# A change to a kernel

A Trainium2 kernel in Tile. Each change is traced through the code before it is run; then its result is given, and at the end why.

## The inputs

From the reference program:

~~~python
D_MODEL = 2048
BATCH = 1
SEQ = 512
DEPTH = 2
CHUNK = 64
N_MIXERS = 2
Q_BLOCK = 128
MLA_HEADS = 16
QK_NOPE = 128
QK_ROPE = 64
V_HEAD = 128
Q_LORA = 512
KV_LORA = 512
ROPE_THETA = 10000.0
MLA_QK = QK_NOPE + QK_ROPE
MLA_WIDTH = MLA_HEADS * V_HEAD
MLA_IN = Q_LORA + KV_LORA + QK_ROPE + MLA_WIDTH
ML_HEADS = 8
ML_QK = 128
ML_V = 256
ML_QK_WIDTH = ML_HEADS * ML_QK
ML_WIDTH = ML_HEADS * ML_V
CONV_W = 4
ML_IN = 2 * ML_QK_WIDTH + 2 * ML_WIDTH + 2 * ML_HEADS + ML_WIDTH
ALPHA = (2 * DEPTH) ** 0.25
BETA = (8 * DEPTH) ** -0.25
EPS = 1e-6
kernel_name = 'hybrid_mla_mlstm_deepnorm'
_drawn_inputs = setup_inputs
def setup_inputs(seed: int = 0) -> dict:
    key = jax.random.key(seed)
    ks = jax.random.split(key, 20)
    n_a = (DEPTH + N_MIXERS - 1) // N_MIXERS
    n_b = DEPTH // N_MIXERS
    def nrm(k, shape, scale):
        return jax.random.normal(k, shape, jnp.float32) * scale
    x = nrm(ks[0], (BATCH, SEQ, D_MODEL), 1.0)
    offsets = jax.random.randint(ks[1], (BATCH, 1), 0, 4096, dtype=jnp.int32)
    positions = offsets + jnp.arange(SEQ, dtype=jnp.int32)[None, :]
    mla_w_in = nrm(ks[2], (n_a, D_MODEL, MLA_IN), D_MODEL ** -0.5)
    mla_q_norm = 1.0 + nrm(ks[3], (n_a, Q_LORA), 0.02)
    mla_w_qb = nrm(ks[4], (n_a, Q_LORA, MLA_HEADS * MLA_QK), Q_LORA ** -0.5)
    mla_kv_norm = 1.0 + nrm(ks[5], (n_a, KV_LORA), 0.02)
    mla_w_kvb = nrm(ks[6], (n_a, KV_LORA, MLA_HEADS * (QK_NOPE + V_HEAD)), KV_LORA ** -0.5)
    mla_w_out = nrm(ks[7], (n_a, MLA_WIDTH, D_MODEL), BETA * MLA_WIDTH ** -0.5)
    ml_w_in = nrm(ks[8], (n_b, D_MODEL, ML_IN), D_MODEL ** -0.5)
    ml_conv_w = nrm(ks[9], (n_b, CONV_W, 2 * ML_QK_WIDTH), CONV_W ** -0.5)
    ml_conv_b = nrm(ks[10], (n_b, 2 * ML_QK_WIDTH), 0.02)
    i_bias = nrm(ks[11], (n_b, ML_HEADS), 0.1)
    f_bias = jnp.linspace(3.0, 6.0, ML_HEADS, dtype=jnp.float32)[None, :] + nrm(ks[12], (n_b, ML_HEADS), 0.1)
    ml_gate_b = jnp.concatenate([i_bias, f_bias], axis=-1)
    ml_head_norm = 1.0 + nrm(ks[13], (n_b, ML_WIDTH), 0.02)
    ml_w_out = nrm(ks[14], (n_b, ML_WIDTH, D_MODEL), BETA * ML_WIDTH ** -0.5)
    ln_w = 1.0 + nrm(ks[15], (DEPTH, D_MODEL), 0.02)
    ln_b = nrm(ks[16], (DEPTH, D_MODEL), 0.02)
    return {'x': x, 'positions': positions,
            'mla_w_in': mla_w_in, 'mla_q_norm': mla_q_norm, 'mla_w_qb': mla_w_qb,
            'mla_kv_norm': mla_kv_norm, 'mla_w_kvb': mla_w_kvb, 'mla_w_out': mla_w_out,
            'ml_w_in': ml_w_in, 'ml_conv_w': ml_conv_w, 'ml_conv_b': ml_conv_b,
            'ml_gate_b': ml_gate_b, 'ml_head_norm': ml_head_norm, 'ml_w_out': ml_w_out,
            'ln_w': ln_w, 'ln_b': ln_b}
def setup_inputs(seed=0):
    import zlib
    import numpy as np
    out = dict(_drawn_inputs(seed))
    spreads = {}
    factors = {'mla_q_norm': 8.0, 'mla_kv_norm': 8.0, 'ml_conv_b': 8.0, 'ml_head_norm': 8.0}
    for name, (base, spread) in spreads.items():
        noise = np.random.default_rng([zlib.crc32(name.encode()), seed]).standard_normal(out[name].shape)
        drawn = base * np.exp(spread * noise) if base else spread * noise
        out[name] = __import__('jax').numpy.asarray(drawn.astype(out[name].dtype))
    for name, factor in factors.items():
        out[name] = (out[name] * factor).astype(out[name].dtype)
    return out
~~~

## The kernel

This version passes the check below.

~~~python
import math
from contextlib import ExitStack
import concourse.bass as bass
import concourse.tile as tile
from concourse import mybir
from concourse._compat import with_exitstack
from concourse.masks import make_identity
F32 = mybir.dt.float32
F32R = mybir.dt.float32r
I32 = mybir.dt.int32
AF = mybir.ActivationFunctionType
ALU = mybir.AluOpType
AX = mybir.AxisListType
P = 128
D_MODEL = 2048
SEQ = 512
KT = D_MODEL // P
NTB = SEQ // P
EPS = 1e-6
ALPHA = 4.0 ** 0.25
H0 = 16
NOPE = 128
ROPE = 64
LORA = 512
QK = NOPE + ROPE
Z0 = 2 * LORA + ROPE
H1 = 8
DK = 128
DV = 256
O_K = H1 * DK
O_V = 2 * H1 * DK
O_O = O_V + H1 * DV
O_G = O_O + H1 * DV
O_Z = O_G + 2 * H1
N_H, N_V, N_T, N_E, N_E2 = 54, 12, 14, 3, 3
N_RAW, N_HL = 3, 3
POOL1 = 10 ** 9
POOL2 = 10 ** 9
LAST = 5
FX = 1.0
FY = 0.8
MAGIC = 12582912.0
TWO_PI = 2.0 * math.pi
def _pieces(value, bits):
    out = []
    for b in bits:
        e = math.floor(math.log2(value)) - b + 1
        p = math.floor(value / 2.0 ** e) * 2.0 ** e
        out.append(p)
        value -= p
    return out + [value]
class Task:
    def __init__(self, gen, ready):
        self.gen, self.ready, self.done, self.free = gen, ready, False, False
class Ahead:
    def __init__(self, makers, ahead):
        self.makers, self.ahead, self.items = makers, ahead, []
    def __len__(self):
        return len(self.makers)
    def __getitem__(self, i):
        while len(self.items) < min(i + 1 + self.ahead, len(self.makers)):
            self.items.append(self.makers[len(self.items)]())
        return self.items[i]
class Kern:
    def __init__(self, ctx, tc):
        self.tc, self.nc = tc, tc.nc
        pool = lambda name, **kw: ctx.enter_context(tc.tile_pool(name=name, bufs=1, **kw))
        self.const = pool("const")
        self.wp = pool("wp")
        self.sb = pool("sb")
        self.psp = pool("psp", space=bass.MemoryType.PSUM)
        self.dram = pool("dram", space=bass.MemoryType.DRAM)
        self.n = 0
        self.clk = 0.0
        self.order = None
        self.units, self.pool_every = 0, 10 ** 9
        self.width = 2
        self.queue, self.active = [], []
    def add(self, gen, delay=0.0):
        t = Task(gen, self.clk + delay)
        self.queue.append(t)
        return t
    def start(self, gen):
        t = Task(gen, self.clk)
        t.free = True
        self.active.append(t)
        self._run(t)
        return t
    def _run(self, t):
        try:
            t.ready = next(t.gen) + self.clk
        except StopIteration:
            t.done = True
            self.active.remove(t)
    def tick(self):
        while True:
            while self.queue and sum(not t.free for t in self.active) < self.width and self.queue[0].ready <= self.clk:
                self.active.append(self.queue.pop(0))
            due = [t for t in self.active if t.ready <= self.clk]
            if not due:
                return
            self._run(min(due, key=lambda t: t.ready))
    def finish(self, t):
        while not t.done:
            if t not in self.active and sum(not a.free for a in self.active) < self.width:
                self.active.append(self.queue.pop(0))
                continue
            self._run(t if t in self.active else self.active[0])
    def name(self, s):
        self.n += 1
        return f"{s}{self.n}"
    def h(self, dt=F32):
        return self.sb.tile([P, SEQ], dt, tag="h", bufs=N_H, name=self.name("h"))
    def v(self, dt=F32):
        return self.sb.tile([P, 516], dt, tag="v", bufs=N_V, name=self.name("v"))
    def t(self, dt=F32):
        return self.sb.tile([P, SEQ], dt, tag="t", bufs=N_T, name=self.name("t"))
    def e(self, dt=F32):
        return self.sb.tile([P, SEQ], dt, tag="e", bufs=N_E, name=self.name("e"))
    def e2(self):
        return self.sb.tile([P, 256], F32, tag="e2", bufs=N_E2, name=self.name("e2"))
    def acc(self):
        return self.psp.tile([P, SEQ], F32, tag="acc", bufs=4, name=self.name("acc"))
    def ps(self):
        return self.psp.tile([P, SEQ], F32, tag="ps", bufs=4, name=self.name("ps"))
    def small(self, w=1, bufs=8):
        return self.const.tile([P, w], F32, tag=f"s{w}", bufs=bufs, name=self.name("s"))
    def behind(self, ins, after):
        for i, a in zip(ins, after):
            self.tc.add_manual_dep(i.ins, a.ins.name, mybir.DependencyInfo(mybir.DependencyClass.NoSync, mybir.DependencyReason.DATA),
                                   reason="issue order")
    def split(self, src, hi, lo, pool=False):
        a = self.nc.scalar.copy(hi, src)
        b = (self.nc.gpsimd if pool else self.nc.vector).tensor_tensor(lo, src, hi.bitcast(F32), op=ALU.subtract)
        return a, b
    def weights(self, src):
        shape = list(src.shape)
        n = math.prod(shape[1:])
        raw = self.wp.tile([P, 1024], F32, tag="raw", bufs=N_RAW, name=self.name("raw"))
        hi = self.wp.tile([P, 1024], F32R, tag="whi", bufs=N_HL, name=self.name("whi"))
        lo = self.wp.tile([P, 1024], F32R, tag="wlo", bufs=N_HL, name=self.name("wlo"))
        if len(shape) == 3:
            view = lambda a: a[:, :n].rearrange("p (k c) -> p k c", k=shape[1])
            self.nc.sync.dma_start(view(raw), src)
        else:
            view = lambda a: a[:, :n].rearrange("p (k h c) -> p k h c", k=shape[1], h=shape[2])
            r = view(raw)
            for k in range(shape[1]):
                self.nc.sync.dma_start(r[:, k], src[:, k])
        self.units += 1
        ins = self.split(raw[:, :n], hi[:, :n], lo[:, :n], self.units % self.pool_every == 0)
        if self.order is not None:
            self.behind(ins, self.order)
        return view(hi), view(lo)
    def mm(self, out, lhsT, rhs, start, stop):
        self.nc.tensor.matmul(out, lhsT, rhs, start=start, stop=stop)
        self.clk += math.prod(rhs.shape[1:]) / 2400.0
    def mm3(self, out, a, b, start, stop):
        self.mm(out, a[0], b[0], start, False)
        self.mm(out, a[0], b[1], False, False)
        self.mm(out, a[1], b[0], False, stop)
    def gemm_b(self, w, row0, col0, x, ncol=2, kts=4):
        nk = len(x)
        out = [self.acc() for _ in range(ncol)]
        for k0 in range(0, nk, kts):
            src = w[row0 + k0 * P : row0 + (k0 + kts) * P, col0 : col0 + ncol * P]
            wh, wl = self.weights(src.rearrange("(k p) c -> p k c", p=P))
            for j in range(ncol):
                js = slice(j * P, (j + 1) * P)
                for k in range(kts):
                    kk = k0 + k
                    self.mm3(out[j], (wh[:, k, js], wl[:, k, js]), x[kk], kk == 0, kk == nk - 1)
                    if k % 2:
                        self.tick()
        return out
    def gemm_a(self, w, col0, x, toks, last=1):
        nk = len(x)
        out = {tb: self.acc() for tb in toks}
        units = []
        for k0 in range(0, nk, 2):
            src = w[k0 * P : (k0 + 2) * P, col0 : col0 + 512]
            src = src.rearrange("(k p) c -> p k c", p=P)
            if nk - 2 * last <= k0 < nk - 2 * N_HL:
                raw = self.wp.tile([P, 1024], F32, tag="raw", bufs=N_RAW, name=self.name("raw"))
                raw = raw.rearrange("p (k c) -> p k c", k=2)
                self.nc.sync.dma_start(raw, src)
                wk = [(self.h(F32R), self.h(F32R)) for _ in range(2)]
                for k in range(2):
                    self.split(raw[:, k], *wk[k])
            else:
                wh, wl = self.weights(src)
                wk = [(wh[:, k], wl[:, k]) for k in range(2)]
            units += [(k0 + k, x[k0 + k], wk[k]) for k in range(2)]
            if nk - 2 * last <= k0 < nk - 2:
                continue
            for i, tb in enumerate(toks):
                s = slice(tb * P, (tb + 1) * P)
                for kk, (xh, xl), wk in units:
                    self.mm3(out[tb], (xh[:, s], xl[:, s]), wk, kk == 0, kk == nk - 1)
                self.tick()
            units = []
        return out
    def rsqrt_small(self, a, w=1):
        nc = self.nc
        y = self.small(w)
        nc.gpsimd.tensor_tensor(y, a, self.mhalf[:, :w], op=ALU.pow)
        return self.newton(y, a, self.small(w), nc.vector)
    def newton(self, y, a, t, eng):
        eng.tensor_tensor(t, y, y, op=ALU.mult)
        eng.tensor_tensor(t, t, a, op=ALU.mult)
        eng.tensor_scalar(t, t, -0.5, 1.5, ALU.mult, ALU.add)
        eng.tensor_tensor(y, y, t, op=ALU.mult)
        return y
    def constants(self):
        nc = self.nc
        c = self.const
        self.ident = c.tile([P, P], F32, name="ident")
        make_identity(nc, self.ident)
        self.ones = c.tile([P, P], F32, name="ones")
        nc.gpsimd.memset(self.ones, 1.0)
        self.mhalf = c.tile([P, 4], F32, name="mhalf")
        nc.gpsimd.memset(self.mhalf, -0.5)
        self.half_pi = c.tile([P, 1], F32, name="half_pi")
        nc.gpsimd.memset(self.half_pi, math.pi / 2)
        warm = c.tile([P, 1], F32, name="warm")
        nc.scalar.copy(warm, self.half_pi)
    def params(self, rope_c, q_norm, kv_norm, conv_w, conv_b, head_norm, gate_b, ln_w, ln_b):
        nc = self.nc
        c = self.const
        self.rope_c = c.tile([P, 2], F32, name="rope_c")
        nc.gpsimd.dma_start(self.rope_c, rope_c)
        rows = self.e()
        loads = [(conv_w[0].rearrange("j (c p) -> (j c) p", p=P), 64), (conv_b[0].rearrange("(c p) -> c p", p=P), 16),
                 (head_norm[0].rearrange("(c p) -> c p", p=P), 16), (ln_w[0].rearrange("(c p) -> c p", p=P), 16),
                 (ln_b[0].rearrange("(c p) -> c p", p=P), 16)]
        r0 = 0
        for src, n in loads:
            nc.gpsimd.dma_start(rows[r0 : r0 + n, 0:P], src)
            r0 += n
        nc.gpsimd.dma_start(rows[0:4, P : 2 * P], q_norm[0].rearrange("(c p) -> c p", p=P))
        nc.gpsimd.dma_start(rows[4:8, P : 2 * P], kv_norm[0].rearrange("(c p) -> c p", p=P))
        tp = self.ps()
        nc.tensor.transpose(tp[:, 0:P], rows[:, 0:P], self.ident)
        nc.tensor.transpose(tp[:, P : P + 8], rows[0:8, P : 2 * P], self.ident[0:8, 0:8])
        par = c.tile([P, P + 8], F32, name="par")
        nc.vector.tensor_copy(par, tp[:, : P + 8])
        self.conv_w = lambda j, ct: par[:, j * 16 + ct : j * 16 + ct + 1]
        self.conv_b = lambda ct: par[:, 64 + ct : 65 + ct]
        self.head_norm = lambda vt: par[:, 80 + vt : 81 + vt]
        self.lnw0 = lambda kt: par[:, 96 + kt : 97 + kt]
        self.lnb0 = lambda kt: par[:, 112 + kt : 113 + kt]
        self.q_norm = lambda j: par[:, 128 + j : 129 + j]
        self.kv_norm = lambda j: par[:, 132 + j : 133 + j]
        self.gate_b = c.tile([P, 1], F32, name="gate_b")
        nc.gpsimd.dma_start(self.gate_b[64:72, :], gate_b[0, 0:H1].rearrange("(h o) -> h o", o=1))
        nc.gpsimd.dma_start(self.gate_b[96:104, :], gate_b[0, H1 : 2 * H1].rearrange("(h o) -> h o", o=1))
    def rope_tables(self, positions):
        nc, V = self.nc, self.nc.vector
        pi = self.e(I32)
        nc.gpsimd.dma_start(pi, positions[0:1, :].broadcast_to([P, SEQ]))
        x, q, cos, sin = self.e(), self.e(), self.v()[:, :SEQ], self.v()[:, :SEQ]
        V.tensor_copy(x, pi)
        V.tensor_scalar(x, x, self.rope_c[:, 0:1], None, ALU.mult)
        big = _pieces(TWO_PI * 4096.0, (12, 12))
        two = _pieces(TWO_PI, (12, 12))
        q1 = self.e()
        def rounded(out, scale):
            V.tensor_scalar(out, x, scale, MAGIC, ALU.mult, ALU.add)
            V.tensor_scalar(out, out, MAGIC, None, ALU.subtract)
        def less(k, c):
            V.scalar_tensor_tensor(x, k, -c, x, op0=ALU.mult, op1=ALU.add)
        rounded(q1, 1.0 / (TWO_PI * 4096.0))
        less(q1, big[0])
        less(q1, big[1])
        rounded(q, 1.0 / TWO_PI)
        for c in two:
            less(q, c)
        less(q1, big[2])
        V.tensor_scalar(x, x, 3.1415925, -3.1415925, ALU.min, ALU.max)
        nc.scalar.activation(sin, x, AF.Sin, scale=self.rope_c[:, 1:2])
        V.scalar_tensor_tensor(q, x, -1.0, x, op0=ALU.mult, op1=ALU.max)
        nc.scalar.activation(cos, q, AF.Sin, bias=self.half_pi[:, 0:1], scale=-1.0)
        self.cos, self.sin = cos, sin
    def rope(self, src, n, use):
        nc = self.nc
        a, b, s = self.e(), self.e(), self.e()
        nc.vector.tensor_tensor(b[:n], src, self.sin[:n], op=ALU.mult)
        for r in range(0, n, 32):
            nc.gpsimd.dma_start(s[r ^ 32 : (r ^ 32) + 32], b[r : r + 32])
        nc.vector.tensor_tensor(a[:n], src, self.cos[:n], op=ALU.mult)
        yield 7.0
        nc.vector.tensor_tensor(a[:n], a[:n], s[:n], op=ALU.add)
        use(a)
    def load_x(self, x):
        nc = self.nc
        def get(kt):
            st = self.t()
            s3 = st.rearrange("p (b c) -> p b c", c=P)
            nc.sync.dma_start(s3, x[0, :, kt * P : (kt + 1) * P].rearrange("(b p) c -> p b c", p=P))
            tp = self.ps()
            for tb in range(NTB):
                nc.tensor.transpose(tp[:, tb * P : (tb + 1) * P], s3[:, tb], self.ident)
            hi, lo = self.h(F32R), self.h(F32R)
            self.order = self.split(tp, hi, lo)
            return hi, lo
        return get
    def rmsnorm_t(self, psums, w, alloc, out):
        nc = self.nc
        c = [self.t() for _ in range(4)]
        for j in range(4):
            nc.scalar.copy(c[j], psums[j])
        s = None
        for j in range(4):
            sq = self.e()
            nc.scalar.activation(sq, c[j], AF.Square)
            if s is not None:
                nc.vector.tensor_tensor(sq, sq, s, op=ALU.add)
            s = sq
        yield 12.0
        tot = self.ps()
        self.mm(tot, self.ones, s, True, True)
        a, y = self.e(), self.e()
        nc.vector.tensor_scalar(a, tot, 1.0 / LORA, EPS, ALU.mult, ALU.add)
        nc.scalar.sqrt(y, a)
        nc.vector.reciprocal(y, y)
        self.newton(y, a, self.e(), nc.vector)
        for j in range(4):
            nc.vector.scalar_tensor_tensor(c[j], c[j], w(j), y, op0=ALU.mult, op1=ALU.mult)
            hi, lo = alloc(), alloc()
            self.split(c[j], hi, lo)
            out.append((hi, lo))
    def mla(self, x, positions, w_in, w_qb, w_kvb, load_params):
        nc = self.nc
        get = self.load_x(x)
        xT = []
        def lora(col0, first):
            ps = [self.acc() for _ in range(4)]
            for k0 in range(0, KT, 2):
                wk = []
                for n in (1, 1) if first and k0 == 0 else (2,):
                    while first and len(xT) < min(k0 + len(wk) + (1 if k0 == 0 else 2), KT):
                        xT.append(get(len(xT)))
                    src = w_in[(k0 + len(wk)) * P : (k0 + len(wk) + n) * P, col0 : col0 + LORA]
                    wh, wl = self.weights(src.rearrange("(k p) c -> p k c", p=P))
                    wk += [(wh[:, k], wl[:, k]) for k in range(n)]
                while first and len(xT) < min(k0 + 4, KT):
                    xT.append(get(len(xT)))
                steps = [(j, k) for j in range(4) for k in range(2)]
                if first and k0 < KT - 2:
                    steps.sort(key=lambda a: a[1])
                for j, k in steps:
                    js = slice(j * P, (j + 1) * P)
                    self.mm3(ps[j], (wk[k][0][:, js], wk[k][1][:, js]), xT[k0 + k], k0 + k == 0, k0 + k == KT - 1)
                self.tick()
            return ps
        ckv, cq = [], []
        c_ps = lora(LORA, True)
        self.order = None
        load_params()
        norms = [self.add(self.rmsnorm_t(c_ps, self.kv_norm, lambda: self.v(F32R)[:, :SEQ], ckv))]
        c_ps = lora(0, False)
        norms.append(self.add(self.rmsnorm_t(c_ps, self.q_norm, lambda: self.h(F32R), cq)))
        self.rope_tables(positions)
        raw = self.wp.tile([P, 1024], F32, tag="raw", bufs=N_RAW, name="kr_raw")
        nc.sync.dma_start(raw.rearrange("p (k c) -> p k c", c=ROPE),
                          w_in[:, 2 * LORA : Z0].rearrange("(k p) c -> p k c", p=P))
        kr_ps = self.acc()
        r3 = raw.rearrange("p (k c) -> p k c", c=ROPE)
        for half in range(2):
            wt = self.wp.tile([P, 1024], F32R, tag="whi", bufs=N_HL, name=f"kr_w{half}")
            w3 = wt.rearrange("p (k c) -> p k c", c=P)
            src = r3[:, half * 8 : half * 8 + 8]
            self.split(src, w3[:, :, 0:ROPE], w3[:, :, ROPE:P])
            for k in range(8):
                kk = half * 8 + k
                self.mm(kr_ps, w3[:, k], xT[kk][0], kk == 0, False)
                self.mm(kr_ps, w3[:, k], xT[kk][1], False, kk == KT - 1)
        kr = self.e()
        nc.scalar.copy(kr[0:ROPE], kr_ps[ROPE:P])
        nc.vector.tensor_tensor(kr[0:ROPE], kr_ps[0:ROPE], kr[0:ROPE], op=ALU.add)
        krh, krl = self.v(F32R)[:, :SEQ], self.v(F32R)[:, :SEQ]
        def k_stack(r):
            nc.scalar.copy(krh[0:ROPE], r[0:ROPE])
            nc.scalar.copy(krh[ROPE:P], r[0:ROPE])
            nc.vector.tensor_tensor(krl[0:ROPE], r[0:ROPE], krh[0:ROPE].bitcast(F32), op=ALU.subtract)
            nc.vector.tensor_tensor(krl[ROPE:P], r[0:ROPE], krh[0:ROPE].bitcast(F32), op=ALU.subtract)
        norms.append(self.start(self.rope(kr[0:ROPE], ROPE, k_stack)))
        g = []
        for p in range(KT // 2):
            for ps in self.gemm_b(w_in, 0, Z0 + 256 * p, xT):
                sz = self.h()
                nc.scalar.activation(sz, ps, AF.Silu)
                g.append(sz)
        for t in norms:
            self.finish(t)
        qv = w_qb.rearrange("(k p) (h c) -> p k h c", p=P, c=QK)
        kv = w_kvb.rearrange("(k p) (h c) -> p k h c", p=P, c=2 * NOPE)
        for grp in range(H0 // 4):
            hs = slice(4 * grp, 4 * grp + 4)
            v_ps = [self.acc() for _ in range(NTB)]
            for k0 in range(0, 4, 2):
                wh, wl = self.weights(kv[:, k0 : k0 + 2, hs, NOPE:])
                for k in range(2):
                    ch, cl = ckv[k0 + k]
                    w2 = (wh[:, k].rearrange("p h c -> p (h c)"), wl[:, k].rearrange("p h c -> p (h c)"))
                    for tb in range(NTB):
                        s = slice(tb * P, (tb + 1) * P)
                        self.mm3(v_ps[tb], (ch[:, s], cl[:, s]), w2, k0 + k == 0, k0 + k == 3)
                        if tb % 2:
                            self.tick()
            vt = []
            for tb in range(NTB):
                hi, lo = self.h(F32R), self.h(F32R)
                self.split(v_ps[tb], hi, lo)
                vt.append((hi, lo))
            for pair in range(2):
                ps2 = slice(4 * grp + 2 * pair, 4 * grp + 2 * pair + 2)
                def project(view, c):
                    out = [self.acc() for _ in range(2)]
                    wh, wl = self.weights(view)
                    for j in range(2):
                        for k in range(4):
                            self.mm3(out[j], (wh[:, k, j], wl[:, k, j]), c[k], k == 0, k == 3)
                            if k % 2:
                                self.tick()
                    res = []
                    for j in range(2):
                        hi, lo = self.h(F32R), self.h(F32R)
                        self.split(out[j], hi, lo)
                        res.append((hi, lo))
                    return res
                kt = project(kv[:, :, ps2, 0:NOPE], ckv)
                qt = project(qv[:, :, ps2, 0:NOPE], cq)
                wh, wl = self.weights(qv[:, :, ps2, NOPE:QK])
                wh, wl = (w.rearrange("p k h c -> p k (h c)") for w in (wh, wl))
                r_ps = self.acc()
                for k in range(4):
                    self.mm3(r_ps, (wh[:, k], wl[:, k]), cq[k], k == 0, k == 3)
                self.tick()
                qr = [self.h(F32R), self.h(F32R)]
                def q_stack(r, qr=qr):
                    for j in range(2):
                        a, b = slice(64 * j, 64 * j + 64), slice(64 - 64 * j, 128 - 64 * j)
                        nc.scalar.copy(qr[j][a], r[a])
                        nc.vector.tensor_tensor(qr[j][b], r[a], qr[j][a].bitcast(F32), op=ALU.subtract)
                rot = self.start(self.rope(r_ps, P, q_stack))
                for j in range(2):
                    hh = 2 * pair + j
                    vs = [(hi[:, hh * P : (hh + 1) * P], lo[:, hh * P : (hh + 1) * P]) for hi, lo in vt]
                    i = 4 * grp + hh
                    g[i] = g[i], self.add(self.attend(qt[j], kt[j], qr[j], (krh, krl), vs, g[i], rot))
        return g
    def attend(self, q, k, qr, kr, vs, g, rot):
        nc = self.nc
        scale = QK ** -0.5
        while not rot.done:
            yield 1.0
        yield 1.5
        big, mid, low = self.t(), self.t(), self.t()
        pt = [mid[:, 384:512], low[:, 0:256], mid[:, 0:384], big]
        for bi in range(NTB):
            n = (bi + 1) * P
            qs = slice(bi * P, (bi + 1) * P)
            s = self.ps()
            self.mm3(s[:, :n], (q[0][:, qs], q[1][:, qs]), (k[0][:, :n], k[1][:, :n]), True, False)
            self.mm(s[:, :n], qr[:, qs], kr[0][:, :n], False, False)
            self.mm(s[:, :n], qr[:, qs], kr[1][:, :n], False, True)
            nc.vector.memset(s[0:64, n - 64 : n], -3.0e38)
            m, b, tot, r = (self.small() for _ in range(4))
            nc.vector.tensor_reduce(m, s[:, :n], AX.X, ALU.max, negate=True)
            nc.vector.tensor_scalar(b, m, scale, None, ALU.mult)
            nc.scalar.activation(pt[bi], s[:, :n], AF.Exp, bias=b, scale=scale, accum_out=tot)
            nc.vector.reciprocal(r, tot)
            nc.vector.tensor_scalar(pt[bi], pt[bi], r, None, ALU.mult)
            yield 1.0 if bi < 3 else 4.5
        hi = [self.t(F32R) for _ in range(3)]
        lo = [self.t(F32R) for _ in range(3)]
        part = lambda a: [a[0], a[1][:, 0:384], a[2][:, 0:256], a[1][:, 384:512]]
        hi, lo = part(hi), part(lo)
        for kb in range(NTB):
            tp = self.ps()
            n = (NTB - kb) * P
            for bi in range(kb, NTB):
                nc.tensor.transpose(tp[:, (bi - kb) * P : (bi - kb + 1) * P], pt[bi][:, kb * P : (kb + 1) * P], self.ident)
                self.clk += 0.107
            self.split(tp[:, :n], hi[kb], lo[kb])
            yield 0.5 if kb < 3 else 3.0
        o = self.ps()
        for kb in range(NTB):
            self.mm3(o[:, kb * P :], vs[kb], (hi[kb], lo[kb]), kb == 0, kb == NTB - 1)
        nc.vector.tensor_tensor(g, o, g, op=ALU.mult)
    def out_proj(self, w_out, g, resid, finish, last=1):
        nc = self.nc
        r, tasks = {}, []
        stats = {tb: self.const.tile([P, 4, 6], F32, tag="bn", bufs=4, name=self.name("bn")) for tb in range(NTB)}
        blocks = [((0, 1, 2, 3), 0), ((0, 1, 2, 3), 1)] + [(p, c) for p in ((0, 1), (2, 3)) for c in (2, 3)]
        for toks, cb in blocks:
            self.pool_every = POOL2 if len(toks) == 2 else POOL1
            for tb in toks:
                t = r[tb, cb] = self.t()
                resid(tb, cb, t)
            out = self.gemm_a(w_out, cb * 512, g, toks, last if toks[0] == 2 and cb == 3 else 1)
            for tb in toks:
                t = r[tb, cb]
                nc.vector.scalar_tensor_tensor(t, t, ALPHA, out[tb], op0=ALU.mult, op1=ALU.add)
                nc.vector.bn_stats(stats[tb][:, cb], t)
            if cb == 3:
                moments = {}
                for tb in toks:
                    mv, a = self.small(2, 4), self.small()
                    nc.vector.bn_aggr(mv, stats[tb])
                    nc.vector.tensor_scalar(a, mv[:, 1:2], EPS, None, ALU.add)
                    moments[tb] = mv[:, 0:1], self.rsqrt_small(a)
                tasks.append(self.add(finish(toks, r, moments)))
        return tasks
    def gates(self, w_in, x):
        nc = self.nc
        raw = self.wp.tile([P, 1024], F32, tag="raw", bufs=N_RAW, name="g_raw")
        r3 = raw[:, : KT * 16].rearrange("p (k c) -> p k c", c=16)
        nc.sync.dma_start(r3, w_in[:, O_G:O_Z].rearrange("(k p) c -> p k c", p=P))
        ps = self.acc()
        for half in range(2):
            wt = self.wp.tile([P, 1024], F32R, tag="whi", bufs=N_HL, name=f"g_w{half}")
            nc.gpsimd.memset(wt.bitcast(F32), 0.0)
            w4 = wt.rearrange("p (k a b c) -> p k a b c", a=2, b=2, c=32)
            src = r3[:, half * 8 : half * 8 + 8].rearrange("p k (b c) -> p k b c", c=H1)
            self.split(src, w4[:, :, 0, :, 0:H1], w4[:, :, 1, :, 0:H1])
            w3 = wt.rearrange("p (k c) -> p k c", c=P)
            for k in range(8):
                kk = half * 8 + k
                self.mm(ps, w3[:, k], x[kk][0], kk == 0, False)
                self.mm(ps, w3[:, k], x[kk][1], False, kk == KT - 1)
        return self.gate_rows(ps)
    def gate_rows(self, ps):
        nc, V = self.nc, self.nc.vector
        tmp, gi, lf = self.e(), self.h(), self.h()
        nc.scalar.activation(tmp[0:8], ps[64:72], AF.Identity, bias=self.gate_b[64:72])
        V.tensor_tensor(gi[0:8], ps[0:8], tmp[0:8], op=ALU.add)
        nc.scalar.activation(tmp[32:40], ps[96:104], AF.Identity, bias=self.gate_b[96:104])
        f = self.e()
        V.tensor_tensor(f[0:8], ps[32:40], tmp[32:40], op=ALU.add)
        a, s = self.e(), self.e()
        f, a, s, lf8, gi8 = f[0:8], a[0:8], s[0:8], lf[0:8], gi[0:8]
        V.scalar_tensor_tensor(a, f, -1.0, f, op0=ALU.mult, op1=ALU.min)
        nc.scalar.activation(a, a, AF.Exp)
        V.tensor_scalar(s, a, 2.0, None, ALU.add)
        V.reciprocal(s, s)
        V.tensor_tensor(s, s, a, op=ALU.mult)
        V.tensor_tensor(a, s, s, op=ALU.mult)
        V.tensor_scalar(lf8, a, 1.0 / 17, None, ALU.mult)
        for d in range(15, 1, -2):
            V.scalar_tensor_tensor(lf8, lf8, 1.0 / d, a, op0=ALU.add, op1=ALU.mult)
        V.scalar_tensor_tensor(s, lf8, 1.0, s, op0=ALU.add, op1=ALU.mult)
        V.tensor_scalar(f, f, 0.0, None, ALU.min)
        V.scalar_tensor_tensor(lf8, s, -2.0, f, op0=ALU.mult, op1=ALU.add)
        m, cum, one = self.h(), self.e(), self.e()
        m8, cum, one = m[0:8], cum[0:8], one[0:8]
        nc.gpsimd.memset(one, 1.0)
        V.tensor_tensor_scan(m8, lf8, gi8, 0.0, op0=ALU.add, op1=ALU.max)
        rows = self.h()
        nc.gpsimd.memset(rows[0:64], 0.0)
        nc.scalar.activation(rows[32:40], m8, AF.Exp, scale=-1.0)
        R = [self.h(F32R) for _ in range(3)]
        for a in R:
            nc.gpsimd.memset(a.bitcast(F32), 0.0)
        R = [R[0], R[1][:, 0:384], R[2][:, 0:256], R[1][:, 384:512]]
        for sb in range(NTB):
            n = SEQ - sb * P
            ts = slice(sb * P, SEQ)
            V.tensor_tensor_scan(cum[:, :n], one[:, :n], lf8[:, ts], 0.0, op0=ALU.mult, op1=ALU.add)
            V.tensor_tensor(rows[0:8, sb * P : (sb + 1) * P], gi8[:, sb * P : (sb + 1) * P], cum[:, 0:P], op=ALU.subtract)
            V.tensor_tensor(cum[:, :n], cum[:, :n], m8[:, ts], op=ALU.subtract)
            nc.scalar.copy(R[sb][0:8], cum[:, :n])
            V.tensor_tensor(R[sb][32:40], cum[:, :n], R[sb][0:8].bitcast(F32), op=ALU.subtract)
        self.R = R
        yield 30.0
        tp = self.ps()
        for sb in range(NTB):
            nc.tensor.transpose(tp[:, sb * 64 : (sb + 1) * 64], rows[0:64, sb * P : (sb + 1) * P], self.ident[0:64, 0:64])
        gt = self.h()
        V.tensor_copy(gt[:, 0:256], tp[:, 0:256])
        self.gt = gt[:, 0:256].rearrange("p (s c) -> p s c", c=64)
        sel = self.const.tile([P, 8], F32R, name="sel")
        nc.gpsimd.memset(sel.bitcast(F32), 0.0)
        nc.scalar.copy(sel[0:8], self.ident[0:8, 0:8])
        nc.scalar.copy(sel[32:40], self.ident[32:40, 32:40])
        self.sel = sel
    def conv_silu(self, ps, ct):
        nc, V = self.nc, self.nc.vector
        a, y = self.e(), self.e()
        V.tensor_scalar(a, ps, self.conv_w(3, ct), self.conv_b(ct), ALU.mult, ALU.add)
        for d in range(1, 4):
            V.scalar_tensor_tensor(a[:, d:], ps[:, : SEQ - d], self.conv_w(3 - d, ct), a[:, d:], op0=ALU.mult, op1=ALU.add)
        nc.scalar.activation(y, a, AF.Sigmoid)
        nc.gpsimd.tensor_tensor(a, a, y, op=ALU.mult)
        hi, lo = self.h(F32R), self.h(F32R)
        self.split(a, hi, lo)
        return hi, lo
    def gate_out(self, w_in, x, hd):
        nc, V = self.nc, self.nc.vector
        out = []
        o_ps = self.gemm_b(w_in, 0, O_O + hd * DV, x)
        eo = []
        for ps in o_ps:
            y = self.h()
            nc.scalar.activation(y, ps, AF.Sigmoid)
            eo.append(y)
        z_ps = self.gemm_b(w_in, 0, O_Z + hd * DV, x)
        for y, ps in zip(eo, z_ps):
            t = self.e()
            nc.scalar.activation(t, ps, AF.Sigmoid)
            V.tensor_tensor(t, ps, t, op=ALU.mult)
            nc.gpsimd.tensor_tensor(y, y, t, op=ALU.mult)
            out.append(y)
        return out
    def cell(self, hd, q, k, vs, gate, gscr):
        nc, V = self.nc, self.nc.vector
        part = lambda a: [a[0], a[1][:, 0:384], a[2][:, 0:256], a[1][:, 384:512]]
        d = part([self.t() for _ in range(3)])
        hi = part([self.t(F32R) for _ in range(3)])
        lo = part([self.t(F32R) for _ in range(3)])
        sel = self.sel[0:64, hd : hd + 1].broadcast_to([64, P])
        for sb in range(NTB):
            n = SEQ - sb * P
            rb = self.ps()
            self.mm(rb[:, :n], sel, self.R[sb][0:64], True, True)
            nc.scalar.activation(d[sb], rb[:, :n], AF.Exp, bias=self.gt[:, sb, hd : hd + 1])
            nc.gpsimd.affine_select(out=d[sb][:, 0:P], in_=d[sb][:, 0:P], compare_op=ALU.is_ge, fill=0.0,
                                    base=0, pattern=[[1, P]], channel_multiplier=-1)
            s = self.ps()
            ss = slice(sb * P, (sb + 1) * P)
            self.mm3(s[:, :n], (k[0][:, ss], k[1][:, ss]), (q[0][:, sb * P :], q[1][:, sb * P :]), True, True)
            V.scalar_tensor_tensor(d[sb], s[:, :n], DK ** -0.5, d[sb], op0=ALU.mult, op1=ALU.mult)
            self.split(d[sb], hi[sb], lo[sb])
            yield 1.5 if sb < 3 else 3.0
        c0 = (hd % 2) * 258
        hn = {}
        def values(tb):
            hp = self.ps()
            for sb in range(tb + 1):
                blk = slice((tb - sb) * P, (tb - sb + 1) * P)
                sh, sl = hi[sb][:, blk], lo[sb][:, blk]
                vh, vl = vs[sb]
                self.mm(hp[:, 0:258], sh, vh[:, c0 : c0 + 258], sb == 0, False)
                self.mm(hp[:, 0:258], sl, vh[:, c0 : c0 + 258], False, False)
                self.mm(hp[:, 0:256], sh, vl[:, c0 : c0 + 256], False, sb == tb)
            rd, ss, a = self.small(), self.small(), self.small()
            V.tensor_copy(a, hp[:, 256:257])
            V.scalar_tensor_tensor(a, a, -1.0, a, op0=ALU.mult, op1=ALU.max)
            V.tensor_tensor(a, a, self.gt[:, tb, 32 + hd : 33 + hd], op=ALU.max)
            V.reciprocal(rd, a)
            t = hn[tb] = self.e2()
            nc.scalar.activation(t, hp[:, 0:DV], AF.Square, scale=rd, accum_out=ss)
            V.tensor_scalar(ss, ss, 1.0 / DV, EPS, ALU.mult, ALU.add)
            y = self.rsqrt_small(ss)
            V.tensor_tensor(y, y, rd, op=ALU.mult)
            V.tensor_scalar(t, hp[:, 0:DV], y, None, ALU.mult)
        def turn(tb):
            tp = self.ps()
            for j in range(2):
                nc.tensor.transpose(tp[:, j * P : (j + 1) * P], hn[tb][:, j * P : (j + 1) * P], self.ident)
                self.clk += 0.107
            ts = slice(tb * P, (tb + 1) * P)
            for j in range(2):
                V.scalar_tensor_tensor(gate[j][:, ts], tp[:, j * P : (j + 1) * P], self.head_norm(2 * hd + j),
                                       gate[j][:, ts], op0=ALU.mult, op1=ALU.mult)
        for tb in range(NTB):
            values(tb)
            yield 2.5
            if tb:
                turn(tb - 1)
        yield 3.0
        turn(NTB - 1)
        if gscr is not None:
            for i in range(2):
                nc.sync.dma_start(gscr[(2 * hd + i) * P : (2 * hd + i + 1) * P], gate[i])
    def v_block(self, w_in, x, pair, toks):
        out = self.gemm_a(w_in, O_V + pair * 512, x, toks)
        res = {}
        for tb in toks:
            hi, lo = self.v(F32R), self.v(F32R)
            self.nc.gpsimd.memset(hi.bitcast(F32), 1.0)
            view = lambda a: a.rearrange("p (h c) -> p h c", c=258)[:, :, 0:DV]
            self.split(out[tb].rearrange("p (h c) -> p h c", c=DV), view(hi), view(lo))
            res[tb] = (hi, lo)
        return res
    def mlstm(self, w_in, x, gscr, late):
        tasks = []
        for pair in range(H1 // 2):
            if pair == 0:
                vs = self.v_block(w_in, x, 0, (0, 1))
                vs.update(self.v_block(w_in, late, 0, (2, 3)))
                self.pool_every = POOL1
                rows = self.add(self.gates(w_in, x))
            else:
                vs = self.v_block(w_in, x, pair, (0, 1, 2, 3))
            gate = self.gate_out(w_in, x, 2 * pair)
            q_ps = self.gemm_b(w_in, 0, pair * 256, x)
            q = [self.conv_silu(q_ps[j], 2 * pair + j) for j in range(2)]
            k_ps = self.gemm_b(w_in, 0, O_K + pair * 256, x)
            k = [self.conv_silu(k_ps[j], 8 + 2 * pair + j) for j in range(2)]
            if pair == 0:
                self.finish(rows)
            for j in range(2):
                hd = 2 * pair + j
                if j:
                    gate = self.gate_out(w_in, x, hd)
                t = self.add(self.cell(hd, q[j], k[j], vs, gate, gscr if pair < 3 else None))
                tasks.append((t, gate))
        return tasks
@with_exitstack
def hybrid_trunk_kernel(ctx: ExitStack, tc: tile.TileContext, x, positions, mla_w_in, mla_q_norm, mla_w_qb, mla_kv_norm,
                        mla_w_kvb, mla_w_out, ml_w_in, ml_conv_w, ml_conv_b, ml_gate_b, ml_head_norm, ml_w_out,
                        ln_w, ln_b, rope_c, out):
    K = Kern(ctx, tc)
    nc = tc.nc
    K.constants()
    params = lambda: K.params(rope_c, mla_q_norm, mla_kv_norm, ml_conv_w, ml_conv_b, ml_head_norm, ml_gate_b, ln_w, ln_b)
    n1 = K.dram.tile([SEQ, D_MODEL], F32, name="n1")
    gscr = K.dram.tile([D_MODEL, SEQ], F32, name="gscr")
    rows = lambda a, tb, cb: a[tb * P : (tb + 1) * P, cb * 512 : (cb + 1) * 512]
    g = K.mla(x, positions, mla_w_in[0], mla_w_qb[0], mla_w_kvb[0], params)
    x1 = []
    def resid0(tb, cb, t):
        nc.scalar.dma_start(t, rows(x[0], tb, cb))
    turned = {(0, 1): 0, (2, 3): 0}
    class Turned:
        def __len__(self):
            return KT
        def __getitem__(self, kt):
            while turned[2, 3] < min(kt + 3, KT):
                K._run(second)
            return x1[kt]
    def finish0(toks, r, moments):
        for tb in toks:
            for cb in range(4):
                t = r[tb, cb]
                nc.vector.tensor_scalar(t, t, moments[tb][0], moments[tb][1], ALU.subtract, ALU.mult)
                nc.gpsimd.dma_start(rows(n1, tb, cb), t)
        yield 5.0
        t0 = toks[0] * P
        for kt in range(KT):
            if toks[0] == 0:
                x1.append((K.h(F32R), K.h(F32R)))
            tp = K.ps()
            for i, tb in enumerate(toks):
                nc.tensor.transpose(tp[:, i * P : (i + 1) * P], r[tb, kt // 4][:, (kt % 4) * P : (kt % 4 + 1) * P], K.ident)
                K.clk += 0.107
            y = K.e2()
            if toks[0] and kt % 2:
                nc.scalar.activation(y, tp[:, :256], AF.Identity, bias=K.lnb0(kt), scale=K.lnw0(kt))
            else:
                nc.vector.tensor_scalar(y, tp[:, :256], K.lnw0(kt), K.lnb0(kt), ALU.mult, ALU.add)
            K.split(y, x1[kt][0][:, t0 : t0 + 256], x1[kt][1][:, t0 : t0 + 256])
            turned[toks] = kt + 1
            yield FY if toks[0] else FX
    def g0(i):
        def f():
            t, task = g[i]
            K.finish(task)
            hi, lo = K.h(F32R), K.h(F32R)
            K.split(t, hi, lo)
            return hi, lo
        return f
    first, second = K.out_proj(mla_w_out[0], Ahead([g0(i) for i in range(H0)], 2), resid0, finish0)
    K.finish(first)
    cells = K.mlstm(ml_w_in[0], x1, gscr, Turned())
    def bcast(src, cb):
        t = K.h()
        nc.scalar.dma_start(t, src[0:1, cb * 512 : (cb + 1) * 512].broadcast_to([P, 512]))
        return t
    def g1(i):
        def f():
            task, gate = cells[i // 2]
            K.finish(task)
            hi, lo = K.h(F32R), K.h(F32R)
            t = gate[i % 2]
            if i < 12:
                t = K.wp.tile([P, 1024], F32, tag="raw", bufs=N_RAW, name=K.name("g_raw"))[:, :SEQ]
                nc.sync.dma_start(t, gscr[i * P : (i + 1) * P])
            K.split(t, hi, lo)
            return hi, lo
        return f
    ln0 = {}
    def resid1(tb, cb, t):
        nc.scalar.dma_start(t, rows(n1, tb, cb))
        if cb not in ln0:
            ln0[cb] = bcast(ln_w[0:1], cb), bcast(ln_b[0:1], cb)
        w, b = ln0[cb]
        nc.gpsimd.tensor_tensor(t, t, w, op=ALU.mult)
        nc.gpsimd.tensor_tensor(t, t, b, op=ALU.add)
    ln1 = {}
    def finish1(toks, r, moments):
        for tb in toks:
            for cb in range(4):
                if cb not in ln1:
                    ln1[cb] = bcast(ln_w[1:2], cb), bcast(ln_b[1:2], cb)
                w, b = ln1[cb]
                t = r[tb, cb]
                nc.vector.scalar_tensor_tensor(t, t, moments[tb][0], w, op0=ALU.subtract, op1=ALU.mult)
                nc.vector.scalar_tensor_tensor(t, t, moments[tb][1], b, op0=ALU.mult, op1=ALU.add)
                nc.sync.dma_start(rows(out[0], tb, cb), t)
                yield 2.0
    for t in K.out_proj(ml_w_out[0], Ahead([g1(i) for i in range(KT)], 2), resid1, finish1, LAST):
        K.finish(t)
_INS = ["x", "positions", "mla_w_in", "mla_q_norm", "mla_w_qb", "mla_kv_norm", "mla_w_kvb", "mla_w_out", "ml_w_in",
        "ml_conv_w", "ml_conv_b", "ml_gate_b", "ml_head_norm", "ml_w_out", "ln_w", "ln_b"]
def _rope_constants():
    import numpy as np
    p = np.arange(P)
    freq = 10000.0 ** (-2.0 * (p % 32) / ROPE)
    return np.stack([freq, np.where(p % 64 < 32, 1.0, -1.0)], axis=1).astype(np.float32)
def kernel(**inputs):
    import numpy as _np
    import concourse.bacc as _bacc
    from concourse.bass_utils import run_bass_kernel_spmd as _run
    nc = _bacc.Bacc("TRN2", target_bir_lowering=False, num_devices=1)
    arrays, args = {}, []
    given = [(name, _np.ascontiguousarray(inputs[name])) for name in _INS] + [("rope_c", _rope_constants())]
    for name, a in given:
        arrays[f"in_{name}_dram"] = a
        args.append(nc.dram_tensor(f"in_{name}_dram", a.shape, mybir.dt.from_np(a.dtype), kind="ExternalInput").ap())
    args.append(nc.dram_tensor("out_0_dram", (1, SEQ, D_MODEL), F32, kind="ExternalOutput").ap())
    with tile.TileContext(nc) as tc:
        hybrid_trunk_kernel(tc, *args)
    r = _run(nc, [arrays], core_ids=[0])
    return r.results[0]["out_0_dram"]
~~~

## The check

Each version is built for the chip and then run in the instruction-level simulator with its race detector on. The run must end, and the outputs must be finite and agree with the reference within bounds. A version can fail by a data race, a semaphore race, a deadlock, NaN or inf, wrong values, a read of memory that it has not written, or a refusal by the build. The simulator fills memory that was never written with NaN and refuses most reads of bytes that still belong to an earlier tile. Tile gives a tile its slot at its first write; tiles of one tag take their slots in the order in which the code first writes them, while other ready work may be reordered; a deadlock over slots is found when the kernel is built.

## Change 1, to the kernel above

~~~diff
--- before.py
+++ after.py
@@ -34,6 +34,9 @@
 O_Z = O_G + 2 * H1
 N_H, N_V, N_T, N_E, N_E2 = 54, 12, 14, 3, 3
 N_RAW, N_HL = 3, 3
+N_RAW = 4
+N_E = 2
+N_T = 13
 POOL1 = 10 ** 9
 POOL2 = 10 ** 9
 LAST = 5
~~~

### Trace

1. The diff has one hunk, three constants after `N_RAW, N_HL = 3, 3`.
 - `N_RAW = 4`: tag "raw" in `wp`, [P, 1024] F32, 4096 bytes per partition per slot, goes from 3 to 4 slots.
 - `N_E = 2`: tag "e" in `sb`, [P, SEQ] F32, 2048 bytes per slot, goes from 3 to 2.
 - `N_T = 13`: tag "t" in `sb`, 2048 bytes per slot, goes from 14 to 13.
 No PSUM tag, shape, index or operand changes. `h()`, `v()`, `e2()`, `acc()` and `ps()` keep their counts.

2. Is there space? Raw adds 4096 bytes; e gives back 2048 and t gives back 2048. The net is 0 bytes per partition, so the SBUF total equals the total before. Every user of "raw" passes `bufs=N_RAW`, including `kr_raw`, `g_raw` and the reloads in `g1`, so the tag has one count. That closes the space question.

3. Does a fourth raw slot break anything? Each raw is written by `nc.sync.dma_start` and read by `split`. More slots only let loads run further ahead. `whi` and `wlo` still have 3 slots, and their reuse waits on matmuls as before. Nothing is lost here.

4. Which code holds the most e tiles at once? `params` holds one, `rows`. It is released after the two transposes. Two slots suffice.

5. `rmsnorm_t`, the square loop: at j=0 sq0 is written. At j=1 sq1 is written and `tensor_tensor(sq, sq, s)` reads sq0, so two are live, then sq0 is released. At j=3 sq2 and sq3 are live, then sq3 only. Two slots suffice for this part.

6. `rmsnorm_t`, after `yield 12.0`: `self.mm(tot, self.ones, s, True, True)` reads sq3 and releases it. `tensor_scalar(a, tot, ...)` writes a (slot one). `nc.scalar.sqrt(y, a)` writes y (slot two). Then `self.newton(y, a, self.e(), nc.vector)` runs: its first line `eng.tensor_tensor(t, y, y, op=ALU.mult)` is the first write of a third e tile. Can a or y be released before it? The second line, `eng.tensor_tensor(t, t, a, op=ALU.mult)`, reads a and also reads t, so it cannot precede the first write of t. The last line reads and writes y after t is finished. So t waits for a slot held by a or y, and both releases depend on t. Three tiles are live at once with two slots, and the cycle is closed by data dependencies, so no reordering opens it.

7. Is the same true elsewhere? `rope_tables`: pi and x are written, and `V.tensor_copy(x, pi)` frees pi. `rounded(q1, ...)` takes that slot. Then `rounded(q, 1.0 / TWO_PI)` first-writes q while x is live and q1 is still read by `less(q1, big[2])`. That last call updates x after the three `less(q, c)` calls, so it follows q's write. Again three are live, a second certain cycle.

8. `rope`: b is written, s is written by the DMAs from b, and b is then free. a can take that slot, so two suffice. `conv_silu` holds a and y, two. `gate_rows` holds f, a and s together: `V.reciprocal(s, s)` and `V.tensor_tensor(s, s, a, ...)` run while `f` is read later, together with `s`, in `V.scalar_tensor_tensor(lf8, s, -2.0, f, ...)`. A third cycle is there.

9. Does "t" with 13 slots matter? `attend` uses 3 plus 6. `out_proj` holds 8 tiles after two blocks, 12 after the pair (0,1), and 14 once `r[3, 2]` is loaded. With 13, `r[3, 2]` must wait for a release by `finish0` of the first pair. Those normalisations and transposes do not read `r[3, 2]`, so this may be only a delay. It is left open, since it comes after the steps above.

10. Could a read of stale bytes come instead? Tile gives the slot at first write and waits for releases, so the third tile is never placed over a live one. The shortage is a wait, and no value is spoiled.

11. Weighing: space is neutral and the raw growth is harmless. The e tag falls one below the three live tiles of `newton` in `rmsnorm_t`, of `rope_tables`, and of `gate_rows`. These are certain on every schedule. The forecast is a slot deadlock found when the kernel is built, met first around `newton` in `rmsnorm_t` or in `rope_tables`.

Verdict before the run: it deadlocks (chance of passing: 2 in 100).

### Result

The version deadlocked.

~~~text
DeadlockException: Deadlock detected!
Tile e125_678 (needed by I-679, InstTensorTensor from kernel.py::212) is waiting for a slot of tag 'e' of pool 'sb' (bufs=2); all of that tag's slots are held by e123_673, e124_674.
Tile whi207_1174 (needed by I-1177, InstTensorCopy from kernel.py::136) is waiting for a slot of tag 'whi' of pool 'wp' (bufs=3); all of that tag's slots are held by whi198_1084, whi201_1114, whi204_1144.
Tile acc196_1082 (needed by I-1101, InstMatmult from kernel.py::159) is waiting for a slot of tag 'acc' of pool 'psp' (bufs=4); all of that tag's slots are held by acc152_848, acc159_899, acc160_900, acc195_1081.
Tile raw222_1299 (needed by I-1302, InstDMACopy from kernel.py::147) is waiting for a slot of tag 'raw' of pool 'wp' (bufs=4); all of that tag's slots are held by raw206_1173, raw213_1209, raw216_1239, raw219_1269.
If the tiles on a line above must be live at the same time, raise bufs= for their tag or give some of them another tag.
  line 827, in kernel: with tile.TileContext(nc) as tc:
~~~

## Trying a fix

Step 6 found it: `e125_678`, first written by I-679 in `newton`, cannot get a slot while `e123_673` and `e124_674` hold both (bufs=2). `N_E = 2` is the fault. Returning to 3 costs 2048 bytes, taken from tag "h", where a 54th tile can wait.

~~~diff
--- before.py
+++ after.py
@@ -36,5 +36,5 @@
 N_RAW, N_HL = 3, 3
 N_RAW = 4
-N_E = 2
+N_H = 53
 N_T = 13
 POOL1 = 10 ** 9
~~~

Three e slots serve `newton`, `rope_tables` and `gate_rows`. Space stays level: raw adds 4096 bytes, t and h give back 2048 each. With 53 h slots, 32 xT, 8 cq and 14 silu tiles are one too many, but the last z matmuls release xT and need only acc and weight slots. `r[3, 2]` on 13 t slots can wait for `finish0`. A hidden cycle in h or t is the main risk. Chance of passing: 77 in 100.

The patched version passed the check.

The run confirms that three e slots end the deadlock, and that 53 h slots and 13 t slots leave no cycle; the patched version was not run on a chip. The patch cures the fault and keeps `N_RAW = 4` and `N_T = 13`. It gives up the cut of tag "e" and one h slot of room for overlap. No run tested either count alone. The constant serves `rope_tables`, `rope` and `gate_rows` too.

## Why change 1 failed

The deciding rule is that a tile takes a slot at its first write, and that a slot comes free only after the last use of the tile in it. A tag therefore needs as many slots as it has tiles that the data dependencies keep live together. The first half of the rule, the slot at first write, comes from the check's description of slots. Before the change the third slot of tag "e", from `N_E` = 3 in the tuple, held the scratch tile passed as `self.e()` to `newton` while `a` and `y` were live. The message's lines on `whi`, `acc` and `raw` are likely knock-on waits behind the stalled normalisation.

On a chip. The build stops while the instructions are being ordered, so no program exists and nothing reaches a chip.

The trace in hindsight. Step 6 decided it, and the message and the passing run bear it out. Step 8 is false in one part: for `rope`, "b is then free. a can take that slot, so two suffice". That holds where the source is `r_ps`, which is PSUM. In the call with `kr[0:ROPE]`, the source is itself an `e` tile, still read by the `self.cos` product when `s` is first written from `b`. So `kr`, `b` and `s` are three live tiles, a further cycle that the trace missed. The cycles named in steps 7 and 8 (`rope_tables`, `gate_rows`) are sound by the code but were not run alone; the patched version gives them three slots. Step 9 left 13 `t` slots open; the patched version keeps 13 and passes, so the wait of `r[3, 2]` closes no cycle there.

To carry over. When a tag's `bufs` is cut, count the live tiles at each first write of that tag, including scratch tiles allocated in a call's arguments and source operands passed in from the caller under the same tag.
